# A change to a kernel

A Trainium2 kernel in raw Bass. Each change is traced through the code before it is run; then its result is given, and at the end why.

## The inputs

From the reference program:

~~~python
D_MODEL = 1024
BATCH = 1
SEQ = 256
DEPTH = 2
CHUNK = 64
Q_BLOCK = 128
D_MIX = D_MODEL
N_GROUPS = 4
GROUP_WIDTH = D_MIX // N_GROUPS
HEAD_DIM = 64
GROUP_HEADS = GROUP_WIDTH // HEAD_DIM
MLA_Q_LORA = D_MODEL // 4
MLA_KV_LORA = D_MODEL // 8
MLA_NOPE = HEAD_DIM
MLA_ROPE = HEAD_DIM // 2
MLA_V = HEAD_DIM
ROPE_BASE = 10000.0
DIFF_QK = HEAD_DIM // 2
IDX_HEADS = 8
IDX_DIM = 32
TOPK_MAX = 256
CONV_WIDTH = 3
NUM_BUCKETS = 32
MAX_DISTANCE = 128
N_BIAS_HEADS = 2 * GROUP_HEADS + GROUP_HEADS
NORM_EPS = 1e-6
NEG = -1e30
IN_COLS = sum(w for _, w in IN_SPLITS)
GRID_W = 64
CTX_LEN = 256
WIN_H = 8
WIN_W = 16
HD_A = 64
H_A = D_MODEL // 2 // HD_A
H_B = 4
DV_B = D_MODEL // 2 // H_B
DK_B = DV_B // 2
MLSTM_CHUNK = 64
HD_C = 128
H_C = D_MODEL // HD_C
KV_C = max(H_C // 4, 1)
ROPE_THETA = 10000.0
N_EXPERTS = 16
EXP_PER_GROUP = N_EXPERTS // N_GROUPS
TOP_K = 2
D_FF_EXPERT = D_MODEL // 2
N_EVEN = (DEPTH + 1) // 2
N_ODD = DEPTH // 2
D_MIX_2 = H_A * HD_A + H_B * DV_B
def setup_inputs(seed=0):
    out = dict(first_inputs(seed))
    for name, value in second_inputs(seed + 1).items():
        if name != "x":
            out[name + "_2"] = value
    return out
def setup_inputs(seed=0):
    import zlib
    import numpy as np
    out = dict(_drawn_inputs(seed))
    spreads = {}
    factors = {'mla_qa_g': 4.393,
     'mla_kva_g': 2.927,
     'na_q_norm_g_2': 4.927,
     'na_k_norm_g_2': 8.0,
     'na_rpb_2': 64.0,
     'gqa_q_norm_g_2': 8.0,
     'gqa_k_norm_g_2': 7.853}
    for name, (base, spread) in spreads.items():
        noise = np.random.default_rng([zlib.crc32(name.encode()), seed]).standard_normal(out[name].shape)
        drawn = base * np.exp(spread * noise) if base else spread * noise
        out[name] = __import__('jax').numpy.asarray(drawn.astype(out[name].dtype))
    for name, factor in factors.items():
        out[name] = (out[name] * factor).astype(out[name].dtype)
    return out
~~~

## The kernel

This version passes the check below. Parts that the changes do not touch are left out, as marked.

~~~python
import math
from contextlib import ExitStack
import numpy as np
import concourse.bass as bass
from concourse import mybir
F32 = mybir.dt.float32
ALU = mybir.AluOpType
ACT = mybir.ActivationFunctionType
AX = mybir.AxisListType.X
P = 128
D = 1024
KC = D // P
S = 256
T2 = 2 * S
# ... lines 15 to 17 left out
NEG = -1e30
GONE = -3e38
HEADS = 4
# ... lines 21 to 57 left out
for _n, _w in (("ident", P), ("rot1", P), ("rot2", P), ("halves", P), ("share", 1), ("ones", P), ("late", P), ("early", P),
# ... lines 59 to 79 left out
def constants():
    t = np.zeros((P, CONST_W), np.float32)
    def put(name, a):
        lo, hi = CONST[name]
        t[:a.shape[0], lo:hi] = a
    i = np.arange(P)
    put("ident", np.eye(P))
# ... lines 87 to 108 left out
    put("late", 1e30 * (i[:, None] > i[None, :]))
    put("early", 1e30 * (i[:, None] < i[None, :]))
    diag = np.where((i[:, None] < 64) & (i[None, :] >= 64), NEG, 0.0)
    put("chunk", np.concatenate([diag, np.zeros((P, P)), diag], 1))
# ... lines 113 to 136 left out
def build(nc, dr, const_d, out_d, bias_d, rpb_d, ada_d, xrow_d, yrow_d):
    with ExitStack() as ctx:
        def sb(name, shape):
            return ctx.enter_context(nc.sbuf_tensor(name, shape, F32))
        def sem(name):
            return ctx.enter_context(nc.semaphore(name))
# ... lines 143 to 175 left out
        def phase():
            at = [0]
            def take(*shape):
                n = int(np.prod(shape))
                lo = at[0]
                at[0] += n
                assert at[0] <= ARENA, at[0]
                v = arena[:, lo:lo + n]
                if len(shape) == 2:
                    v = v.rearrange("p (a b) -> p a b", a=shape[0])
                if len(shape) == 3:
                    v = v.rearrange("p (a b c) -> p a b c", a=shape[0], b=shape[1])
                return v
            return take
# ... lines 190 to 193 left out
        def cst(name, rows=P):
            lo, hi = CONST[name]
            return const[0:rows, lo:hi]
        ident = cst("ident")
# ... lines 198 to 207 left out
        widx = t1(NB, 8)
        shifted = t1(12 * S)
        t1 = phase()
        t1(12 * S + 2 * 512 + 768 + 256 + 1024 + 512 + 2048 + 5 * 512 + 256 + 16)
        conv_b, conv_c, conv_h = (t1(2, S) for _ in range(3))
        v_a, v_b, v_c = (t1(NB, S) for _ in range(3))
        relu = t1(2, 512)
        index = t1(3 * P)
        taken = t1(8)
        unsel = t1(3 * P)
        probs_m = t1(2, 3 * P)
        kr_and_ki = t1(2 * KC * P)
        kr_w = kr_and_ki[:, 0:KC * P].rearrange("p (k c) -> p k c", k=KC)
        ki_w = kr_and_ki[:, KC * P:].rearrange("p (k c) -> p k c", k=KC)
        o_sq = t1(2 * S)
        barred = kr_and_ki[:, 0:HEADS * 3 * P].rearrange("p (h k) -> p h k", h=HEADS)
        rel_row = arena[0:12, ARENA - 3 * P:ARENA]
        x_in = arena[:, 8192:8192 + 4096].rearrange("p (s b d) -> p s b d", s=2, b=NB)
        h1 = h_t[:, 0:KC * S].rearrange("p (c t) -> p c t", c=KC)
        y1 = h_t[:, KC * S:2 * KC * S].rearrange("p (c t) -> p c t", c=KC)
        h2 = h_t[:, :].rearrange("p (c t) -> p c t", c=KC)
        t2 = phase()
        nq_t, nk_t = t2(4, T2), t2(4, T2)
        nv = t2(4, 512)
        no_bias = t2(S)
        near = t2(NAH, 6 * GRID)
        head_sq = t2(2, T2)
        mq_t, mk_t = t2(2, T2), t2(2, T2)
        mv = t2(4, 4 * 129)
        near_raw = arena[:, ARENA - NAH * 6 * GRID:ARENA]
        t3 = phase()
        t3(4 * T2)
# ... lines 240 to 245 stand in the diff
        g_abs, g_soft = t3(4, 16), t3(4, 16)
        g_in, g_lf = t3(4, 36), t3(4, 36)
        row_store = sb("row_store", [P, 5, T2])
        i_row, f_row, s_row, c_row, m_row = (row_store[0:36, k, :] for k in range(5))
        ada_in = row_store[0:2 * 6 * KC, 0:DEPTH, :].rearrange("r l (q p) -> r l q p", q=4)
        col = t3(4, 2, 36)
        wgt_of = [t3(4, T2), h_t[:, 0:4 * T2].rearrange("p (j t) -> p j t", j=4)]
        qk_of = [t3(4, T2), h_t[:, 4 * T2:8 * T2].rearrange("p (j t) -> p j t", j=4)]
        den = sb("den", [P, 2, 2])
        t4 = phase()
        gq_t = t4(8, S)
        gk_t = t4(2, T2)
        gv = t4(4, S)
        g_sq = t4(2, T2)
        raw = t4(2, T2)
        rsin = t4(2, T2)
        yo_t = t4(8, S)
        t5 = phase()
        h_tok = t5(4, D)
        y_two = t5(4, D)
        x_rows = t5(D)
        xg_t = t5(KC, P)
        silu_t, act_s = t5(FF), t5(FF)
        act_t = t5(4, P)
        y_rows = t5(D)
        score, sel, pick, work = (t5(4, EXPERTS) for _ in range(4))
        spread = t5(4, EXPERTS)
        row_f = t5(2, 4)
        part = t5(2, 4)
        most = t5(1)
        logit_t = y_two[:, 0, 0:T2]
        count = t5(EXPERTS)
# ... lines 278 to 292 left out
        bank = {f: [ctx.enter_context(nc.psum_tensor(f"ps_{f}{i}", [P, 512], F32)) for i in range(2)] for f in FAM}
        filled = {f: sem(f"{f}_filled") for f in FAM}
        drained = {f: sem(f"{f}_drained") for f in FAM}
# ... lines 296 to 308 left out
        vector_step = sem("vector_step")
        scalar_step = sem("scalar_step")
        x_ready = sem("x_ready")
        sq_ready = sem("sq_ready")
        xn_ready = sem("xn_ready")
        h_ready = sem("h_ready")
        rep_ready = sem("rep_ready")
        lora_sq_ready = sem("lora_sq_ready")
        lora_ready = sem("lora_ready")
        krot_ready = sem("krot_ready")
        qrot_ready = sem("qrot_ready")
        relu_used = sem("relu_used")
        unsel_ready = sem("unsel_ready")
        barred_ready = sem("barred_ready")
        bias1_ready = sem("bias1_ready")
        rel_row_ready = sem("rel_row_ready")
        max_ready = sem("max_ready")
        probs_scaled = sem("probs_scaled")
        y_ready = sem("y_ready")
        ada_used = sem("ada_used")
        o_sq_ready = sem("o_sq_ready")
        lam_ready = sem("lam_ready")
        lam_exped = sem("lam_exped")
        cond_zeroed = sem("cond_zeroed")
        cond_ready = sem("cond_ready")
        ada_stored = [sem(f"ada_stored{i}") for i in range(2)]
        ada_loaded = [sem(f"ada_loaded{l}") for l in range(DEPTH)]
        ada_summed = sem("ada_summed")
        mod_ready = sem("mod_ready")
        near_ready = sem("near_ready")
        head_sq_ready = sem("head_sq_ready")
        head_ready = sem("head_ready")
        gate_abs_ready = sem("gate_abs_ready")
# ... lines 342 to 348 stand in the diff
        zeros_ready = sem("zeros_ready")
        zeroed = sem("zeroed")
        scattered = sem("scattered")
        x_loaded = sem("x_loaded")
        y_stored = sem("y_stored")
        gathered = [sem(f"gathered{t}") for t in range(4)]
        first_ready = sem("first_ready")
        part_ready = sem("part_ready")
        weighted = sem("weighted")
        mixed = sem("mixed")
        of_zeroed, of_weights, of_x, of_pe, of_act, of_dve, of_stored = (
            [sem(f"of_{n}{l}") for l in range(2)]
            for n in ("zeroed", "weights", "x", "pe", "act", "dve", "stored"))
        stream = []
        def k_cols(w, c0, n, k=KC):
            return w.rearrange("(k p) n -> p k n", p=P)[:, :, c0:c0 + n]
        def slot_view(buf, k, n, base=0):
            return ring[:, buf, base:base + k * n].rearrange("p (k n) -> p k n", k=k)
        def add(*parts):
            stream.append(parts)
        def modulation_weights(layer, lo, hi):
            for c in range(lo, hi):
                add(((0, KC, 256), k_cols(dr["ada_w_2"][layer], 256 * c, 256)))
        PROJ1 = [("a_cq", 256), ("a_ckv", 160), ("c_kidx", 40), ("c_qidx", 256), ("b_q", 256), ("b_k", 256),
                 ("b_v", 256), ("a_gate", 256), "uq", "ukv", ("b_gate", 256), ("c_q", 256), ("c_k", 256),
                 ("c_v", 256), "mod", ("c_gate", 256), ("d_b", 256), ("d_c", 256), ("d_h", 256), "mod", ("d_gate", 256)]
        for l in range(DEPTH):
            at = 12 * l
            for item in PROJ1:
                if item == "mod":
                    modulation_weights(0, at, at + 2)
                    at += 2
# ... lines 381 to 421 left out
        mark = {}
        slot_end = {}
        FIRST = EXPERTS * CAP[0]
        STEPS = 2 * HEADS
        BESIDE = range(STEPS - 2, STEPS + 4)
# ... lines 427 to 461 left out
        def _(pe):
            use = {f: 0 for f in FAM}
            slot = [0]
            def claim(f):
                k = use[f]
                use[f] += 1
                if k >= 2:
                    pe.wait_ge(drained[f], k - 1)
                return bank[f][k % 2]
            def weights():
# ... lines 472 to 479 left out
            def chain(out, pairs, ready=None):
                for i, (w, a) in enumerate(pairs):
                    if ready:
                        ready(i)
                    last = pe.matmul(out, w, a, start=(i == 0), stop=(i == len(pairs) - 1))
                return last
            def feature_major(h, n, t0=0, ready=None):
                buf = weights()
# ... lines 488 to 501 left out
            def token_major(h, blocks):
                buf = weights()
# ... lines 504 to 515 left out
            def norm(h, n):
# ... lines 517 to 519 left out
                def pairs(lo, hi):
                    for q in range(lo, hi):
# ... lines 522 to 524 left out
                    if hi == 4:
# ... lines 526 to 528 left out
            def quarter_sum(out, sq, k):
                q = 32 * (k % 4)
                return pe.matmul(out[q:q + 32, :], cst("ones")[:, 0:32], sq, start=(k < 4), stop=(k >= 4))
            def sum_quarters(n):
# ... lines 533 to 535 left out
                pe.matmul(b[:, 0:n], cst("share").to_broadcast([P, P]), root[:, 1, 0:n], start=True, stop=True
# ... lines 537 to 542 left out
            def out_projection(h, n, slot_out):
                for i in range(4):
                    slot_out(slot_view(weights(), KC, 256))
# ... lines 546 to 552 left out
            def x_turned(s):
                for c in range(0, KC, 2):
                    b = claim("turn")
                    for cc in range(2):
                        for t in range(NB):
                            lo = cc * S + t * P
                            last = pe.transpose(b[:, lo:lo + P], x_in[:, s, t, (c + cc) * P:(c + cc + 1) * P], ident)
# ... lines 560 to 563 left out
            pe.transpose(b[:, 0:ROWS_A], rows_a[0:ROWS_A, :], ident[0:ROWS_A, 0:ROWS_A]).then_inc(filled["turn"], 1)
            def later_setup():
                pe.wait_ge(later_loaded, SETUP_B)
                b = claim("proj")
                pe.matmul(b[0:12, 0:3 * P], rel_tab[:, :], cst("bucket", 32), start=True, stop=True
# ... lines 569 to 571 left out
                pe.transpose(b[:, 0:ADA_ROWS], rows_b[0:ADA_ROWS, :], ident[0:ADA_ROWS, 0:ADA_ROWS]).then_inc(filled["turn"], 1)
# ... lines 573 to 575 left out
            def modulation():
                b = claim("proj")
                for half in range(2):
                    w = slot_view(weights(), KC, 256)
# ... lines 580 to 592 left out
            def attention(units, beside=(), extra=None):
# ... lines 594 to 596 left out
                for i in range(n + 2):
                    if i < n:
                        units[i][0]()
                    if 1 <= i <= n:
# ... lines 601 to 604 left out
                        for j in range(nk):
                            last = pe.transpose(b[:, j * P:(j + 1) * P], probs[:, u % 2, j * P:(j + 1) * P], ident)
# ... lines 607 to 624 left out
            for l in range(DEPTH):
                feature_major(h1, S, ready=mixer_input())
                buf = weights()
# ... lines 628 to 634 left out
                buf = weights()
# ... lines 636 to 650 left out
                pe.matmul(b[:, 0:S], cst("rot1"), ckv_kr[:, 1, :], start=True, stop=True).then_inc(filled["outp"], 1)
                pe.wait_ge(lora_sq_ready, l + 1)
                b = claim("proj")
                chain(b[:, 0:S], [(cst("ones"), lora_sq[:, k, :]) for k in range(2)])
                chain(b[:, S:2 * S], [(cst("ones"), lora_sq[:, 2, :])]).then_inc(filled["proj"], 1)
# ... lines 656 to 669 left out
                if l == 0:
                    pe.wait_ge(bias_loaded, 16)
                    for h in range(0, 12, 2):
                        b = claim("proj")
                        chain(b[:, :], [(cst("flip"), shifted[:, h * S:(h + 2) * S])]).then_inc(filled["proj"], 1)
                    mark["bias"] = use["proj"]
# ... lines 676 to 678 left out
                buf = weights()
# ... lines 680 to 689 left out
                buf = weights()
# ... lines 691 to 703 left out
                pe.matmul(b[:, 0:S], cst("rot1"), qr_raw, start=True, stop=True).then_inc(filled["outp"], 1)
# ... lines 705 to 749 left out
                def subln():
                    pe.wait_ge(o_sq_ready, l + 1)
                    b = claim("proj")
                    chain(b[:, :], [(cst("halves"), o_sq)]).then_inc(filled["proj"], 1)
# ... lines 754 to 766 left out
            def modulation_turned(l):
                pe.wait_ge(ada_summed, l + 1)
                b = claim("outp")
                pe.transpose(b[:, 0:12 * KC], ada_in[:, l, 0, :], ident[0:12 * KC, 0:12 * KC]).then_inc(filled["outp"], 1)
# ... lines 771 to 773 left out
            for c in range(0, NAH * 6 * GRID, 512):
                b = claim("outp")
                chain(b[:, :], [(cst("flip"), near_raw[:, c:c + 512])]).then_inc(filled["outp"], 1)
# ... lines 777 to 779 left out
            def head_sums(sel, buf):
# ... lines 781 to 783 left out
                chain(b[:, :], [(cst(sel), buf[:, (head_n[0] - 1) % 2, :])]).then_inc(filled["proj"], 1)
                mark["head", head_n[0]] = use["proj"]
            for c in range(8):
                if c % 2 == 0:
                    w = slot_view(weights(), KC, 256)
# ... lines 789 to 800 left out
            w = slot_view(weights(), KC, 16)
# ... lines 802 to 839 left out
            attention(units, range(1, 3 * NAH, 4))
            feature_major(h2, T2)
            pe.wait_ge(gate_ready, 1)
            for g in (g_in, g_lf):
                b = claim("proj")
                for t in range(4):
                    last = pe.matmul(b[0:36, t * P:(t + 1) * P], g[:, t, :], ident, start=True, stop=True)
                last.then_inc(filled["proj"], 1)
            mark["rows"] = use["proj"]
            token_major(h2, 4)
            token_major(h2, 4)
            feature_major(h2, T2)
            feature_major(h2, T2)
            k_m = use["proj"]
            pe.wait_ge(scan_ready, 1)
            b = claim("proj")
            for t in range(4):
                for q, r in enumerate((c_row, s_row)):
                    lo = (2 * t + q) * 36
                    last = pe.matmul(b[:, lo:lo + 36], r[:, t * P:(t + 1) * P], ident[0:36, 0:36], start=True, stop=True)
            last.then_inc(filled["proj"], 1)
            got("proj", k_m)
            step_done = {}
            def products(h):
                p0 = 64 * (h % 2)
                for j in range(4):
                    q0 = 0 if j < NB else S
                    b = claim("proj")
                    chain(b[:, q0:T2], [(mk_t[p0:p0 + 64, h // 2, j * P:(j + 1) * P], mq_t[p0:p0 + 64, h // 2, q0:T2])]
                          ).then_inc(filled["proj"], 1)
                mark["qk", h] = use["proj"]
            def running_max(i):
# ... lines 872 to 884 stand in the diff
                pe.wait_ge(wgt_masked, i + 1)
                for i0 in (0, 2):
                    b = claim("outp")
                    for t in (i0, i0 + 1):
                        last = chain(b[:, (t - i0) * 129:(t - i0 + 1) * 129],
                                     [(wgt_of[i % 2][:, j, t * P:(t + 1) * P], mv[:, j, h * 129:(h + 1) * 129])
                                      for j in SEEN[d][t]])
                    last.then_inc(filled["outp"], 1)
# ... lines 893 to 903 stand in the diff
                if 0 <= h < HEADS and i % 2 == 0:
                    got("outp", mark["pv", 2 * h + 1])
                    b = claim("turn")
                    for t in range(4):
                        last = pe.transpose(b[:, t * P:(t + 1) * P], hacc[:, t, h * P:(h + 1) * P], ident)
                    last.then_inc(filled["turn"], 1)
                    mark["hturn", h] = use["turn"]
                if h >= 1 and i % 2 == 0:
                    head_sums("ones", head_sq)
                if i in BESIDE:
                    modulation()
            pe.wait_ge(head_ready, 12)
            def slot_out(w):
                for c in range(2):
                    b = claim("outp")
                    chain(b[:, :], [(w[:, k, c * P:(c + 1) * P], nq_t[:, k, :] if k < 4 else ym_t[:, k - 4, :])
                                    for k in range(KC)]).then_inc(filled["outp"], 1)
            mark["x_even"] = use["outp"] + 8
            out_projection(h2, T2, slot_out)
            def experts(l):
                n = T2 if l == 0 else S
                t0 = T2 - n
                h = h_t[:, 0:KC * n].rearrange("p (c t) -> p c t", c=KC)
                ready = mixer_input()
                b = claim("proj")
                for k in range(KC):
                    q = 32 * (k % 4)
                    ready(k)
                    last = pe.matmul(b[q:q + 32, 0:n], router_w[:, k, :], h[:, k, :], start=(k < 4), stop=(k >= 4))
                last.then_inc(filled["proj"], 1)
                k_logit = use["proj"]
                for t in range(n // P):
                    for c in range(0, KC, 4):
                        b = claim("proj")
                        for j in range(4):
                            last = pe.transpose(b[:, j * P:(j + 1) * P], h[:, c + j, t * P:(t + 1) * P], ident)
                        last.then_inc(filled["proj"], 1)
                    if t == 0:
                        got("proj", k_logit)
                        b = claim("proj")
                        for u in range(n // P):
                            last = pe.matmul(b[:, u * EXPERTS:(u + 1) * EXPERTS], logit_t[:, u * P:(u + 1) * P],
                                             cst("quarters"), start=True, stop=True)
# ... lines 947 to 951 left out
                else:
                    for t in range(NB):
                        for c in range(0, KC, 4):
                            b = claim("proj")
                            for j in range(4):
                                last = pe.transpose(b[:, j * P:(j + 1) * P], x_t[:, c + j, S + t * P:S + (t + 1) * P], ident)
                            last.then_inc(filled["proj"], 1)
                    for c in range(0, KC, 4):
                        b = claim("proj")
                        for j in range(4):
                            g = mod[:, l, 5 * KC + c + j, 0:1].to_broadcast([P, P])
                            last = pe.matmul(b[:, j * P:(j + 1) * P], g, ident, start=True, stop=True)
# ... lines 964 to 968 left out
                chain(b[:, 0:ne], [(cst("before"), chosen)])
                chain(b[:, ne:2 * ne], [(cst("ones"), chosen)]).then_inc(filled["score"], 1)
# ... lines 971 to 992 left out
                def rows_turned(e):
                    pe.wait_ge(x_loaded, 16 * (EXPERTS - 1) * l + 16 * e)
                    for q in range(2):
                        b = bank["turn"][(t0 + q) % 2]
                        for j in range(4):
                            turned = (b[:, j * cap:(j + 1) * cap], x_rows[0:cap, (4 * q + j) * P:(4 * q + j + 1) * P],
                                      ident[0:cap, 0:cap])
# ... lines 1000 to 1026 left out
                def act_turned(e):
                    pe.wait_ge(drained["score"], s0 + 1 + 2 * e)
                    b = bank["score"][(s0 + 1) % 2]
                    for j in range(wide // P):
                        last = pe.transpose(b[:, j * P:(j + 1) * P], act_s[:, j * P:(j + 1) * P], ident)
# ... lines 1032 to 1072 left out
                with pe.If(pe.value_load(most_i[0:1, l:l + 1], min_val=0, max_val=n) > CAP[l]):
                    wv = [slot_view((n0 + c) % RING, 4, FF) for c in range(RING)]
                    def tile(i, first=False):
                        pe.wait_ge(of_weights[l], 96 + 96 * i)
                        pe.wait_ge(of_x[l], 16 + 16 * i)
                        for q in range(2):
                            for j in range(4):
                                last = pe.transpose(bank["turn"][q][:, j * P:(j + 1) * P],
                                                    x_rows[:, (4 * q + j) * P:(4 * q + j + 1) * P], ident)
# ... lines 1082 to 1087 left out
                        for j in range(4):
                            last = pe.transpose(bank["score"][1][:, j * P:(j + 1) * P], act_s[:, j * P:(j + 1) * P], ident)
# ... lines 1090 to 1102 left out
                for t in range(n // P if l == 0 else 0):
                    pe.wait_ge(mixed, 4 * l + t + 1)
                    for c in range(0, KC, 4):
                        b = claim("turn")
                        for j in range(4):
                            last = pe.transpose(b[:, j * P:(j + 1) * P], h_tok[:, t, (c + j) * P:(c + j + 1) * P], ident)
# ... lines 1109 to 1121 left out
            for c in range(6):
                if c < 4:
                    feature_major(h2, S, S, ready if c == 0 else None)
                else:
                    if c == 4:
                        w = slot_view(weights(), KC, 256)
# ... lines 1128 to 1136 left out
                chain(b[:, :], [(cst("rot2"), raw[:, c % 2, :])]).then_inc(filled["outp"], 1)
# ... lines 1138 to 1163 left out
        def _(act):
            use = {f: 0 for f in FAM}
            steps = [0]
            def take(f):
                k = use[f]
                use[f] += 1
                act.wait_ge(filled[f], k + 1)
                return bank[f][k % 2]
# ... lines 1172 to 1175 left out
            def evac(out, func=ACT.Copy, n=512, **kw):
                b = take("proj")
# ... lines 1178 to 1186 left out
            def rms_root(n):
                evac(root[:, 1, 0:n], n=n)
                evac(root[:, 0, 0:n], ACT.Sqrt, n, scale=1.0 / D, bias=EPS)
# ... lines 1190 to 1195 left out
            def later_setup():
                b = take("proj")
                act.activation(rel_row, b[0:12, 0:3 * P], ACT.Copy).then_inc(drained["proj"], 1)
                act.wait_ge(lam_ready, 1)
                act.activation(lam_exp[:, :], lam_sum[:, :], ACT.Exp).then_inc(lam_exped, 1)
# ... lines 1201 to 1212 left out
            def softmax(regions, maps=1, sign=1.0):
# ... lines 1214 to 1217 left out
                for m in range(maps):
                    b = take("score")
# ... lines 1220 to 1222 left out
                    for r, (lo, hi) in enumerate(regions):
                        q = 2 * m + r
                        ins = act.activation(dst[:, lo:hi], b[:, lo:hi], ACT.Exp, scale=sign, bias=negmax[:, u % 2, q:q + 1],
# ... lines 1226 to 1236 left out
            for l in range(DEPTH):
# ... lines 1238 to 1245 left out
                b = take("proj")
                act.activation(kidx_t, b[:, 0:S], ACT.Copy)
                act.activation(widx.rearrange("p a b -> p (a b)"), b[:, S:S + 16], ACT.Copy, scale=IDX_SCALE
# ... lines 1249 to 1252 left out
                b = take("proj")
                act.activation(root[:, 0, 0:S], b[:, 0:S], ACT.Sqrt, scale=1.0 / 256, bias=EPS)
                act.activation(root[:, 0, S:2 * S], b[:, S:2 * S], ACT.Sqrt, scale=1.0 / 128, bias=EPS
                               ).then_inc(drained["proj"], 1)
                evac(bq_t, scale=DIFF_SCALE)
                for j in range(8):
# ... lines 1259 to 1261 left out
                    b = take("score")
# ... lines 1263 to 1271 left out
                evac(qn_t, scale=MLA_SCALE)
                evac(qr_raw, n=S, scale=MLA_SCALE)
# ... lines 1274 to 1276 left out
                evac(sq_t, scale=DSA_SCALE)
# ... lines 1278 to 1286 left out
                warm_up(ACT.Exp)
                two = [(0, P), (P, 3 * P)]
                for i in range(3 * HEADS):
# ... lines 1290 to 1296 left out
                    if i == 2 * HEADS - 1:
                        evac(root[:, 0, :], ACT.Sqrt, scale=1.0 / 64, bias=EPS)
# ... lines 1299 to 1302 left out
            def shift(h, l, which, n):
                for i, s in enumerate((1, 0) if n == T2 else (0,)):
                    for c in range(KC):
# ... lines 1306 to 1308 left out
                        ins = act.activation(v, v, ACT.Identity, scale=gain[:, l, which, s, c:c + 1],
                                             bias=mod[:, l, 24 * which + c, s:s + 1])
# ... lines 1311 to 1316 left out
            def head_root(i, width, scale=True):
                if i >= 2:
                    act.wait_ge(head_ready, i - 1)
                evac(root[:, i % 2, :], ACT.Sqrt, scale=1.0 / width if scale else 1.0, bias=EPS if scale else EPS * width)
# ... lines 1321 to 1323 left out
            for c in range(9):
                if c < 8:
                    b = take("proj")
# ... lines 1327 to 1337 left out
            for c in range(2):
                evac(mq_t[:, c, :], scale=64 ** -0.5)
            warm_up(ACT.Exp)
# ... lines 1341 to 1345 left out
            step(act.activation(g_soft, g_abs, ACT.Exp, scale=-1.0))
            act.activation(g_soft, g_soft, ACT.Ln, bias=1.0).then_inc(gate_soft_ready, 1)
            for c in range(2):
                evac(mk_t[:, c, :])
            for r in (i_row, f_row):
                b = take("proj")
                act.activation(r, b[0:36, :], ACT.Copy).then_inc(drained["proj"], 1)
            mv4 = mv.rearrange("p b (h c) -> p b h c", h=HEADS)
            for s in range(2):
                for t in (0, 2):
                    b = take("proj")
                    act.activation(mv4[:, t:t + 2, 2 * s:2 * s + 2, 0:P],
                                   b[:, :].rearrange("p (b h c) -> p b h c", b=2, h=2), ACT.Copy
                                   ).then_inc(drained["proj"], 1)
            for c in range(4):
                evac(mo_t[:, c, :], ACT.Sigmoid)
            b = take("proj")
            bv = b[:, 0:288].rearrange("p (t q r) -> p t q r", t=4, q=2)
            act.activation(col[:, :, 0, :], bv[:, :, 0, :], ACT.Copy)
            act.activation(col[:, :, 1, :], bv[:, :, 1, :], ACT.Exp, scale=-1.0).then_inc(drained["proj"], 1)
            act.wait_ge(drained["proj"], use["proj"])
            def products(h):
                if h >= 2:
                    act.wait_ge(wgt_masked, 2 * h - 2)
                for j in range(4):
                    q0 = 0 if j < NB else S
                    b = take("proj")
                    act.activation(qk_of[h % 2][:, j, q0:T2], b[:, q0:T2], ACT.Copy).then_inc(drained["proj"], 1)
            def weights(i):
                h, d = i // 2, i % 2
                r = 32 * d + h
                wgt = wgt_of[i % 2]
                if i >= 2:
# ... lines 1379 to 1391 stand in the diff
            for i in range(STEPS + 4):
                h = i // 2 - 1
                if h >= 1 and i % 2 == 1:
                    head_root(8 + h - 1, P)
                if i - 1 in BESIDE:
                    modulation_out()
                if i + 1 < STEPS:
                    if (i + 1) % 2 == 0:
                        products((i + 1) // 2)
                    weights(i + 1)
                if 0 <= h < HEADS and i % 2 == 1:
                    act.wait_ge(drained["turn"], mark["hturn", h])
                    head_square(ym_t[:, h, :], head_sq)
            modulation_out()
            def experts(l, wait):
                n = T2 if l == 0 else S
                h = h_t[:, 0:KC * n].rearrange("p (c t) -> p c t", c=KC)
                squares(h, T2 - n, n, wait)
                rms_root(n)
                shift(h, l, 1, n)
                warm_up(ACT.Sigmoid)
                evac(logit_t[:, 0:n], n=n)
                for t in range(n // P):
                    for c in range(0, KC, 4):
                        b = take("proj")
                        act.activation(h_tok[:, t, :].rearrange("p (k a) -> p k a", k=KC)[:, :, 16 * c:16 * c + 64],
                                       b[:, :].rearrange("p (a k) -> p k a", k=KC), ACT.Copy).then_inc(drained["proj"], 1)
                    if t == 0:
                        evac(score[:, 0:n // P, :], ACT.Sigmoid, n // P * EXPERTS)
                if l == 1:
                    for t in range(NB):
                        for c in range(0, D, 512):
                            evac(out_tok[:, t, c:c + 512])
# ... lines 1425 to 1478 left out
                for t in range(n // P):
                    act.wait_ge(gathered[t], 32 * l + 32)
                    act.activation(h_tok[:, t, :], h_tok[:, t, :], ACT.Identity, scale=part[:, 0, t:t + 1]
# ... lines 1482 to 1488 left out
            for c in range(6):
                b = take("proj")
# ... lines 1491 to 1494 left out
                act.activation(raw[:, c % 2, :], b[:, :], ACT.Identity, scale=vec[:, row:row + 1]
# ... lines 1496 to 1499 left out
            warm_up(ACT.Exp)
# ... lines 1501 to 1505 left out
        def _(dve):
            use = {f: 0 for f in FAM}
            steps = [0]
            def take(f):
                k = use[f]
                use[f] += 1
                dve.wait_ge(filled[f], k + 1)
                return bank[f][k % 2]
# ... lines 1514 to 1517 left out
            def turn_copy(out, n=512, rows=P):
                b = take("turn")
# ... lines 1520 to 1528 left out
            def x_turned(s):
                for c in range(0, KC, 2):
                    b = take("turn")
# ... lines 1532 to 1563 left out
            def attention(units, extra=None):
                n = len(units)
                base = unit[0]
                for i in range(n + 2):
                    if 1 <= i <= n:
                        regions, maps, nk, _, scale, _ = units[i - 1]
# ... lines 1570 to 1575 left out
                        if maps == 2:
                            step(dve.tensor_scalar(inv[:, par, 2:4], inv[:, par, 2:4], scale, None, ALU.mult))
                        for r, (lo, hi) in enumerate(regions):
                            ins = dve.tensor_scalar(pr[:, lo:hi], pr[:, lo:hi], inv[:, par, r:r + 1], None, ALU.mult)
                            if maps == 2:
                                step(ins)
                                ins = dve.scalar_tensor_tensor(out=pr[:, lo:hi], in0=probs_m[:, par, lo:hi],
                                                               scalar=inv[:, par, 2 + r:3 + r], in1=pr[:, lo:hi],
                                                               op0=ALU.mult, op1=ALU.add)
                        ins.then_inc(probs_scaled, 1)
                    if i < n:
# ... lines 1587 to 1589 left out
                        for m in range(maps):
                            b = take("score")
                            for r, (lo, hi) in enumerate(regions):
                                q = 2 * m + r
                                most = negmax[:, par, q:q + 1]
                                if callable(lowest):
                                    mask, scale = lowest(m, r)
                                    s = b[:, lo:hi]
                                    if len(mask.shape) == 3:
                                        s = s.rearrange("p (a b) -> p a b", a=2)
                                    ins = dve.tensor_tensor_reduce(out=s, in0=s, in1=mask, scale=scale, scalar=-GONE,
                                                                   op0=ALU.add, op1=ALU.min, accum_out=most)
                                elif lowest:
                                    ins = dve.tensor_reduce(most, b[:, lo:hi], AX, ALU.min)
                                else:
                                    ins = dve.tensor_reduce(most, b[:, lo:hi], AX, ALU.max, negate=True)
# ... lines 1606 to 1611 left out
                    if i >= 2:
                        units[i - 2][3](take("outp")).then_inc(drained["outp"], 1)
                unit[0] += n
            def rotate(dst, src, b, ready):
                step(dve.tensor_tensor(dst, src, cst("cos1"), ALU.mult))
                dve.tensor_tensor(rstd[:, 0:S], b[:, 0:S], cst("sin1"), ALU.mult).then_inc(drained["outp"], 1)
# ... lines 1618 to 1620 left out
            for l in range(DEPTH):
# ... lines 1622 to 1625 left out
                for i, (dst, n, lo) in enumerate(((kr_w, 160, P), (ki_w, 40, 0))):
                    m = first_slot[l * 35 + 1 + i]
                    dve.wait_ge(ring_loaded[m % RING], landed[m])
                    src = slot_view(m % RING, KC, n)[:, :, lo:lo + 32].unsqueeze(2).to_broadcast([P, KC, 4, 32])
# ... lines 1630 to 1632 left out
                b = take("outp")
# ... lines 1634 to 1643 left out
                for t in range(NB):
                    kn = (t + 1) * P
                    lo = 0 if t == 0 else P
                    for g in range(4):
                        idx_n += 1
                        dve.wait_ge(drained["score"], mark["score0", l] + idx_n - 8 * l)
                        for j in range(2):
                            first = g == 0 and j == 0
                            ins = dve.scalar_tensor_tensor(out=index[:, lo:lo + kn],
                                                           in0=relu[:, (idx_n - 1) % 2, j * kn:(j + 1) * kn],
                                                           scalar=widx[:, t, g + 4 * j:g + 4 * j + 1],
                                                           in1=cst("chunk")[:, lo:lo + kn] if first else index[:, lo:lo + kn],
# ... lines 1656 to 1661 left out
                for lo, hi in ((0, P), (P, 3 * P)):
                    for _ in range(TOPK // 8):
                        step(dve.max(taken, index[:, lo:hi]))
                        step(dve.match_replace(index[:, lo:hi], taken, index[:, lo:hi], GONE))
                dve.tensor_scalar(unsel, index, -2e38, NEG, ALU.is_gt, ALU.mult).then_inc(unsel_ready, 1)
                b = take("outp")
                dve.wait_ge(drained["proj"], mark["qr", l])
                rotate(qrot, qr_raw, b, qrot_ready)
                if l == 0:
                    dve.wait_ge(drained["proj"], mark["bias"])
# ... lines 1672 to 1696 left out
                units += [(two, 1, 3, gated(0, h, 0), None, table(cst("chunk"))) for h in range(HEADS)]
# ... lines 1698 to 1713 left out
                for c in range(0, KC, 2):
                    b = take("outp")
# ... lines 1716 to 1730 left out
            def modulation(l):
                b = take("outp")
                bias = ada_b[:, l * 6 * KC:(l + 1) * 6 * KC].unsqueeze(1).to_broadcast([P, 2, 6 * KC])
                dve.tensor_tensor(mod[:, l, :, :].rearrange("p j s -> p s j"),
                                  b[:, 0:12 * KC].rearrange("p (s j) -> p s j", s=2), bias, ALU.add
# ... lines 1736 to 1758 left out
            outside = cst("outside").unsqueeze(1).to_broadcast([P, 8, GRID])
            for c in range(0, NAH * 6, 8):
                b = take("outp")
# ... lines 1762 to 1772 left out
            b = take("outp")
            dve.tensor_tensor(g_raw, b[:, 0:64].rearrange("p (t g) -> p t g", t=4),
                              gate_b[:, :].unsqueeze(1).to_broadcast([P, 4, 16]), ALU.add).then_inc(drained["outp"], 1)
# ... lines 1776 to 1810 left out
            step(dve.tensor_tensor(c_row, i_row, s_row, ALU.subtract))
            step(dve.tensor_tensor_scan(m_row[fw, :], c_row[fw, :], c_row[fw, :], NEG, ALU.max, ALU.max))
            step(dve.tensor_tensor_scan(m_row[bw, 0:S][:, ::-1], c_row[bw, 0:S][:, ::-1], c_row[bw, 0:S][:, ::-1], NEG,
                                        ALU.max, ALU.max))
            step(dve.tensor_tensor_scan(m_row[bw, S:T2][:, ::-1], c_row[bw, S:T2][:, ::-1], c_row[bw, S:T2][:, ::-1],
                                        m_row[bw, 0:1], ALU.max, ALU.max))
            dve.tensor_tensor(s_row, s_row, m_row, ALU.add).then_inc(scan_ready, 1)
            def weights(i):
                h, d = i // 2, i % 2
                dve.wait_ge(drained["score"], mark["weights", i])
                if d == 0:
                    dve.wait_ge(drained["proj"], mark["qk", h])
                for j, lo, hi in [(j, j, j + 1) for j in range(4)] + RANGES[d]:
                    v = wgt_of[i % 2][:, j, lo * P:hi * P]
                    ins = dve.tensor_tensor(v, v, qk_of[h % 2][:, j, lo * P:hi * P], ALU.mult)
                ins.then_inc(wgt_masked, 1)
            def outputs(i):
                h, d = i // 2, i % 2
                r = 32 * d + h
                for i0 in (0, 2):
                    b = take("outp")
                    nd = den[:, 0, :]
                    step(dve.tensor_copy(nd, b[:, P:P + 130:129]))
                    step(dve.scalar_tensor_tensor(out=nd, in0=nd, scalar=-1.0, in1=nd, op0=ALU.mult, op1=ALU.max))
                    step(dve.tensor_tensor(nd, nd, col[:, i0:i0 + 2, 1, r], ALU.max))
                    step(dve.reciprocal(den[:, 1, :], nd))
                    for t in (i0, i0 + 1):
                        num = b[:, (t - i0) * 129:(t - i0) * 129 + P]
                        dst = hacc[:, t, h * P:(h + 1) * P]
                        if d == 0:
                            ins = dve.tensor_scalar(dst, num, den[:, 1, t - i0:t - i0 + 1], None, ALU.mult)
                        else:
                            ins = dve.scalar_tensor_tensor(out=dst, in0=num, scalar=den[:, 1, t - i0:t - i0 + 1],
# ... lines 1844 to 1854 stand in the diff
                if 0 <= h < HEADS and i % 2 == 0:
                    turn_copy(ym_t[:, h, :])
                if h >= 1 and i % 2 == 1:
                    h -= 1
                    head_rstd(8 + h)
                    step(dve.scalar_tensor_tensor(out=ym_t[:, h, :], in0=ym_t[:, h, :], scalar=col_of("ml_g", h),
                                                  in1=rstd[:, :], op0=ALU.mult, op1=ALU.mult))
                    dve.tensor_tensor(ym_t[:, h, :], ym_t[:, h, :], mo_t[:, h, :], ALU.mult).then_inc(head_ready, 1)
            def add_gated(b, c, l, j, streams):
                for i, s in streams:
                    t = slice(T2 - S, T2) if s == 0 else slice(0, S)
                    ins = dve.scalar_tensor_tensor(out=x_t[:, c, t], in0=b[:, i * S:(i + 1) * S],
                                                   scalar=mod[:, l, j + c, s:s + 1], in1=x_t[:, c, t],
                                                   op0=ALU.mult, op1=ALU.add)
                return ins
            BOTH = [(0, 1), (1, 0)]
            for c in range(KC):
                add_gated(take("outp"), c, 0, 2 * KC, BOTH).then_inc(drained["outp"], 1)
            def experts(l):
                n = T2 if l == 0 else S
                nb = n // P
                h = h_t[:, 0:KC * n].rearrange("p (c t) -> p c t", c=KC)
                normalise(h, n)
                if l == 0:
                    modulation_sum(1)
                dve.wait_ge(drained["proj"], mark["router", l])
                sc, se, pk, wk = (t[:, 0:nb, :] for t in (score, sel, pick, work))
                g4 = lambda t: t.rearrange("p b (g e) -> p (b g) e", g=4)
                step(dve.tensor_tensor(se, sc, router_b[:, :].unsqueeze(1).to_broadcast([P, nb, EXPERTS]), ALU.add))
                ps = pair[:, 0:4 * nb, :]
                sg = g4(se)
                dve.tensor_tensor(ps[:, :, 0:3], sg[:, :, 0:3], sg[:, :, 1:4], ALU.add)
                dve.tensor_tensor(ps[:, :, 3:5], sg[:, :, 0:2], sg[:, :, 2:4], ALU.add)
# ... lines 1888 to 1891 left out
                rank = cst("rank")
                def first_largest(src, out, w):
                    bc = lambda t: t.unsqueeze(2).to_broadcast([P, nb, w])
                    rk = rank[:, EXPERTS - w:EXPERTS].unsqueeze(1).to_broadcast([P, nb, w])
# ... lines 1896 to 1901 left out
                gb = gp.rearrange("p b g -> p (b g)").unsqueeze(2).to_broadcast([P, 4 * nb, 4])
# ... lines 1903 to 1912 left out
                b = take("score")
# ... lines 1914 to 1923 left out
                for t in range(nb):
                    ins = dve.tensor_scalar(pick_first[:, t, :], cst("slot"), first_place[:, t:t + 1], None, ALU.is_equal)
                ins.then_inc(first_ready, 1)
                tmp = scratch[:, 0:nb, :]
                step(dve.tensor_tensor(sp, wk, cst(f"base{l}").unsqueeze(1).to_broadcast([P, nb, EXPERTS]), ALU.add))
                for s in range(MORE[l] // EXPERTS):
                    if s == 0:
                        step(dve.scalar_tensor_tensor(out=tmp, in0=wk, scalar=float(CAP[l]),
                                                      in1=cst(f"over{l}").unsqueeze(1).to_broadcast([P, nb, EXPERTS]),
# ... lines 1933 to 1947 left out
                dve.tensor_tensor(part[:, :, 0:nb], part[:, :, 0:nb], tq.unsqueeze(1).to_broadcast([P, 2, nb]), ALU.mult
# ... lines 1949 to 1961 left out
                    dve.tensor_tensor(act_s[:, 0:wide], silu_t[:, 0:wide], bank["score"][s0 % 2][:, 0:wide], ALU.mult
                                      ).then_inc(drained["score"], 1)
                def product_turned(e):
                    dve.wait_ge(filled["score"], s0 + 2 + 2 * e)
                    dve.tensor_copy(act_t.rearrange("p c t -> p (c t)")[:, 0:wide], bank["score"][(s0 + 1) % 2][:, 0:wide]
                                    ).then_inc(drained["score"], 1)
# ... lines 1968 to 1991 left out
                        dve.tensor_tensor(act_s, silu_t, bank["score"][0][:, :], ALU.mult).then_inc(of_dve[l], 1)
                        dve.wait_ge(of_pe[l], 3 + 4 * i)
                        dve.tensor_copy(act_t.rearrange("p c t -> p (c t)"), bank["score"][1][:, :]
                                        ).then_inc(of_dve[l], 1)
# ... lines 1996 to 2000 left out
                if l == 0:
                    for t in range(nb + 1):
                        if t < nb:
                            mix(t).then_inc(mixed, 1)
                        if t >= 1:
                            lo = (t - 1) * P
                            s = 1 if lo < S else 0
                            for c in range(0, KC, 4):
                                b = take("turn")
# ... lines 2010 to 2021 left out
            cos2 = cst("cos2").unsqueeze(1).to_broadcast([P, 2, S])
            sin2 = cst("sin2").unsqueeze(1).to_broadcast([P, 2, S])
            for c in range(6):
                dve.wait_ge(drained["proj"], mark["raw", c])
                b = take("outp")
# ... lines 2027 to 2034 left out
                else:
                    lat = slice(S, T2)
                    dve.tensor_tensor(rs[:, lat], b[:, lat], cst("sin2"), ALU.mult).then_inc(drained["outp"], 1)
                    dve.wait_ge(drained["outp"], use["outp"])
                    step(dve.tensor_tensor(r[:, lat], r[:, lat], cst("cos2"), ALU.mult))
# ... lines 2040 to 2049 left out
            for c in range(0, KC, 2):
                b = take("outp")
# ... lines 2052 to 2058 left out
        def _(pool):
# ... lines 2060 to 2064 left out
            def modulation_rows(lo, hi):
                for k in range(lo, hi):
# ... lines 2067 to 2104 left out
            pool.dma_start(first, zeros[0:CAP[0], :].unsqueeze(1).to_broadcast([CAP[0], EXPERTS, D])).then_inc(zeroed, 16)
# ... lines 2106 to 2212 left out
def kernel(**inputs):
# ... lines 2214 to 2222 left out
    bias = nc.dram_tensor("bias_rows", (12, 3 * P), F32, kind="Internal").ap()
    rpb = nc.dram_tensor("rpb_rows", (2 * NAH * 6, 2 * GRID), F32, kind="Internal").ap()
    ada = nc.dram_tensor("modulation_parts", (DEPTH, 2, 4, 6 * D), F32, kind="Internal").ap()
    rows = [nc.dram_tensor(n, (EXPERTS * CAP[0] + max(MORE) * P, D), F32, kind="Internal").ap() for n in ("expert_in", "expert_out")]
    build(nc, {n: aps[f"in_{n}"] for n in INPUTS}, aps["const_table"], out, bias, rpb, ada, *rows)
    r = run(nc, [arrays], core_ids=[0])
    return r.results[0]["out_0"]
~~~

## The check

Each version is built for the chip and then run in the instruction-level simulator with its race detector on. The run must end, and the outputs must be finite and agree with the reference within bounds. A version can fail by a data race, a semaphore race, a deadlock, NaN or inf, wrong values, a read of memory that it has not written, or a refusal by the build. The simulator fills memory that was never written with NaN and refuses most reads of bytes that still belong to an earlier tile.

## Change 1, to the kernel above

~~~diff
--- before.py
+++ after.py
@@ -240,6 +240,7 @@
         ym_t = t3(4, T2)
         mo_t = t3(4, T2)
         hacc = t3(4, 512)
+        diag = t3(2, T2)
         t3 = phase()
         t3(4 * T2 * 3 + S + NAH * 6 * GRID + 2 * T2 + 4 * T2 + 4 * 4 * 129)
         g_raw = t3(4, 16)
@@ -342,7 +343,7 @@
         gate_soft_ready = sem("gate_soft_ready")
         gate_ready = sem("gate_ready")
         scan_ready = sem("scan_ready")
-        wgt_ready = sem("wgt_ready")
+        diag_ready = sem("diag_ready")
         wgt_masked = sem("wgt_masked")
         chosen_ready = sem("chosen_ready")
         row_ready = sem("row_ready")
@@ -872,13 +873,8 @@
                 h, d = i // 2, i % 2
                 r = 32 * d + h
                 pick_row = ident[0:36, r:r + 1].to_broadcast([36, P])
-                tri = cst("early" if d else "late").unsqueeze(1).to_broadcast([P, 4, P])
                 b = claim("score")
                 chain(b[:, :], [(pick_row, m_row)]).then_inc(filled["score"], 1)
-                b = claim("score")
-                chain(b[:, :].rearrange("p (a b) -> p a b", a=4),
-                      [(pick_row, m_row.rearrange("p (a b) -> p a b", a=4)), (ident, tri)]
-                      ).then_inc(filled["score"], 1)
                 mark["weights", i] = use["score"]
             def weighted_values(i):
                 h, d = i // 2, i % 2
@@ -893,11 +889,12 @@
                 mark["pv", i] = use["outp"]
             products(0)
             running_max(0)
+            running_max(1)
             for i in range(STEPS + 4):
-                if i + 1 < STEPS:
-                    if (i + 1) % 2 == 0:
-                        products((i + 1) // 2)
-                    running_max(i + 1)
+                if i + 1 < STEPS and (i + 1) % 2 == 0:
+                    products((i + 1) // 2)
+                if i + 2 < STEPS:
+                    running_max(i + 2)
                 if i < STEPS:
                     weighted_values(i)
                 h = i // 2 - 1
@@ -1379,13 +1376,12 @@
                     act.wait_ge(filled["outp"], mark["pv", i - 2])
                 b = take("score")
                 for j, lo, hi in RANGES[d]:
-                    ins = act.activation(wgt[:, j, lo * P:hi * P], b[:, lo * P:hi * P], ACT.Exp, scale=-1.0,
-                                         bias=col[:, j, 0, r:r + 1])
-                ins.then_inc(drained["score"], 1)
-                b = take("score")
+                    act.activation(wgt[:, j, lo * P:hi * P], b[:, lo * P:hi * P], ACT.Exp, scale=-1.0,
+                                   bias=col[:, j, 0, r:r + 1])
+                act.wait_ge(diag_ready, i + 1)
                 for j in range(4):
-                    ins = act.activation(wgt[:, j, j * P:(j + 1) * P], b[:, j * P:(j + 1) * P], ACT.Exp, scale=-1.0,
-                                         bias=col[:, j, 0, r:r + 1])
+                    ins = act.activation(wgt[:, j, j * P:(j + 1) * P], diag[:, i % 2, j * P:(j + 1) * P], ACT.Exp,
+                                         scale=-1.0, bias=col[:, j, 0, r:r + 1])
                 ins.then_inc(drained["score"], 1)
             products(0)
             weights(0)
@@ -1844,11 +1840,20 @@
                                                            in1=dst, op0=ALU.mult, op1=ALU.add)
                     ins.then_inc(drained["outp"], 1)
                     dve.wait_ge(drained["outp"], use["outp"])
-            use["score"] += 2 * STEPS
+            def diagonal(i):
+                if i >= 2:
+                    dve.wait_ge(drained["score"], mark["weights", i - 2])
+                tri = cst("early" if i % 2 else "late").unsqueeze(1).to_broadcast([P, 4, P])
+                four = lambda t: t.rearrange("p (a b) -> p a b", a=4)
+                dve.tensor_tensor(four(diag[:, i % 2, :]), four(take("score")[:, :]), tri, ALU.add).then_inc(diag_ready, 1)
+            diagonal(0)
+            diagonal(1)
             weights(0)
             for i in range(STEPS + 4):
                 if i + 1 < STEPS:
                     weights(i + 1)
+                if i + 2 < STEPS:
+                    diagonal(i + 2)
                 if i < STEPS:
                     outputs(i)
                 h = i // 2 - 1
~~~

### Trace

1. The diff in order.
- `diag = t3(2, T2)`: 1024 fp32 per partition, after `hacc` in the third phase.
- Semaphore `wgt_ready` is replaced by `diag_ready`.
- PE `running_max(i)`: the second "score" claim (row plus triangle) is removed, leaving one bank per step.
- PE loop: `running_max(1)` before the loop, then `running_max(i + 2)`.
- ACT `weights(i)`: one `take("score")`; off-diagonal Exp reads the bank, diagonal Exp reads `diag[:, i % 2]` after `diag_ready`; one `drained["score"]` increment.
- DVE: `use["score"] += 2 * STEPS` goes; `diagonal(i)` takes the bank, adds `tri`, writes `diag` and increments `diag_ready`; calls at 0, 1 and then `i + 2`.

2. Place of `diag`. The phase starts with `t3(4 * T2)` = 2048 floats; `ym_t`, `mo_t` and `hacc` are 2048 each, so `hacc` ends at 8192 and `diag` is 8192..9216. In `t2`: nq 0..2048, nk ..4096, nv ..6144, `no_bias` ..6400. With NAH = 8 and GRID = 64 (from H_A and GRID_W), `near` is 6400..9472 and `head_sq` starts at 9472. The second `t3` skip sums to 6144+256+3072+1024+2048+2064 = 14608, so `g_raw` and `wgt_of[0]` lie above; `wgt_of[1]` is in `h_t`. `diag` therefore overlaps only `near` among these. `near` serves neighbourhood attention, which ends before the scan; its masks are DVE operands of `tensor_tensor_reduce`. Before `diagonal(0)` DVE has gone through `scan_ready`, and `filled["score"]` for step 0 comes from PE after `scan_ready`. No live `near` read is printed past that. Later `x_rows` of `t5` sits at 8192..9216; its loads serve the experts, after the last `diag` read. The place of `zeros` is in left-out lines and is not guessed.

3. Counts. PE claims one "score" bank per step, so 8 over STEPS = 8. ACT takes 8 and increments `drained` 8 times. DVE `take`s 8, which replaces 16 skipped for the former two banks per step. All three counters advance by 8, so the experts' later takes still line up. `mark["weights", i]` is set after the one claim, hence `drained` at that mark means ACT has finished step i.

4. Is the double buffer `diag[:, i % 2]` safe? `diagonal(2)` waits `drained["score"]` at `mark["weights", 0]`; that increment is on ACT's last diagonal Exp of step 0, which reads slot 0. ACT's read waits `diag_ready` at `i + 1`; only DVE increments it, once per step and in order. Middle trip i = 5: slot 1, wait for step 3, value 6 at ACT. Last i = 7: wait for step 5, value 8. The slot closes both ways.

5. May PE overwrite a bank DVE still reads? `running_max(2)` claims the bank of step 0 and waits for ACT's drain of step 0. ACT issued that after `act.wait_ge(diag_ready, 1)`, which fires when the DVE add of step 0 completes. The earlier off-diagonal reads of ACT precede the drain on a strict FIFO queue. PE's reuse is ordered after both readers.

6. Deadlock by hand. PE fills 0 and 1. DVE does `diagonal(0)`, `diagonal(1)`, then `weights(0)`. ACT does `weights(0)`: bank 0, `diag_ready` 1, drain 1. PE at i = 0 fills step 2, then waits `wgt_masked` 1, which DVE supplies. DVE at i = 0: `weights(1)` needs ACT step 1 (bank filled, `diag_ready` 2), `diagonal(2)` needs PE's step 2, `outputs(0)` needs PE's `weighted_values(0)`. At i = 1 PE runs `products(1)`, which ACT copies in its i = 1 trip before `weights(2)`; `weights(2)` needs `pv` 0 and `diag_ready` 3, both from trip 0.
Middle trip i = 4: PE's `running_max(6)` needs ACT step 4, issued in ACT trip 3, whose `products(2)` matches PE's trip 3. `head_sums` at PE i = 4 is consumed by `head_root` at ACT i = 5, ahead of `products(3)`, the same "proj" order on both sides. Last: i = 5 fills step 7; at i = 6 no more fills or diagonals. No cycle appears.

7. Arithmetic. Formerly the diagonal blocks held `m_row` plus `ident` times `tri` in PSUM; now the add is on DVE. The triangle is "early" for odd i and "late" for even, matching `d = i % 2`. Masked entries become about 1e30 and Exp with `scale=-1.0` gives 0. Values are unchanged to rounding.

8. Operand legality. The DVE add has one PSUM tensor input and one SBUF constant, fp32, SBUF output; the Trainium skill allows at most one PSUM tensor input on VectorE, so this holds. Both views are [P, 4, P]. ACT's diagonal Exp reads SBUF fp32 with a per-partition bias.

9. Two readers of one bank. Formerly each of these "score" banks had, in these steps, one reader, ACT. Now ACT `b = take("score")` and DVE `four(take("score")[:, :])` use the same k, so the same bank. Both waits are `filled["score"]` >= k + 1. Is there an order between the ACT range reads and the DVE read? ACT's `act.wait_ge(diag_ready, i + 1)` comes after the range activations:
~~~python
act.activation(wgt[:, j, lo * P:hi * P], b[:, lo * P:hi * P], ACT.Exp, scale=-1.0,
act.wait_ge(diag_ready, i + 1)
~~~
so it orders only the diagonal Exps. DVE's waits in `diagonal(i)` concern step i - 2 and `filled`, never ACT's range reads of step i.

10. Does that matter when both only read? For step 0 both engines are released by the one increment of `running_max(0)`: DVE reads all 512 columns on 128 partitions, ACT the off-diagonal columns of the same bank and quadrants. The Trainium skill's PSUM page says ScalarE-read against VectorE-read on one bank and quadrant raises `PSUM_COLLISION` and returns wrong data, at the same or disjoint columns. For step i + 2 DVE tends to read earlier, in its trip i, while ACT reads in its trip i + 1, yet no semaphore enforces this. The pair is unordered on every step. An ordinary memory race needs a write, and there is none here; the conflict rests on the bank rule.

11. Weighing. Space, counts, slot reuse, progress, values and operands close in steps 2 to 8. The one fault found is step 9: ACT and DVE read one PSUM bank with nothing between them, most exposed at step 0. The forecast is a PSUM bank conflict, reported as a data race; the remaining doubt is whether two reads are reported, in which case nothing else found would fail.

Verdict before the run: it fails with a data race (chance of passing: 42 in 100).

### Result

The version failed with a data race.

~~~text
PsumBankConflict: PSUM bank conflict (core 0): Activation READ(ps_score0) and the earlier DVE READ(ps_score0) both use PSUM bank 2, partitions 0-31, and nothing orders them: the earlier instruction is DVE instruction #698 and engine Activation is only synchronized with DVE instructions through #697.
Prior Instruction I-7220 : DVE TensorTensor wait:S[score_filled]>=73 out=[dt.float32@arena_set+8192:[[20400, 128], [1, 512]]] in=[dt.float32@ps_score0_set:[[512, 128], [1, 512]], dt.float32@const_set+641:[[3233, 128], [0, 4], [1, 128]]] op=AluOpType.add  update:S[diag_ready]++1
Current Instruction I-5381 : ACT Activation wait:S[score_filled]>=73 out=[dt.float32@arena_set+15504:[[20400, 128], [1, 384]]] in=[dt.float32@ps_score0_set+128:[[512, 128], [1, 384]], dt.float32@arena_set+15088:[[20400, 128], [1, 1]], -1, 0] func=ActivationFunctionType.Exp 
~~~

## Trying a fix

Step 9 found it. Bank 2 is `ps_score0`; DVE #698 is the `diagonal` add, the Activation is the 384-column range read. Both wait only for `score_filled` 73, and ACT is synchronized only through #697. ACT needs `diag_ready` before its range reads.

~~~diff
--- before.py
+++ after.py
@@ -1376,8 +1376,8 @@
                     act.wait_ge(filled["outp"], mark["pv", i - 2])
                 b = take("score")
+                act.wait_ge(diag_ready, i + 1)
                 for j, lo, hi in RANGES[d]:
                     act.activation(wgt[:, j, lo * P:hi * P], b[:, lo * P:hi * P], ACT.Exp, scale=-1.0,
                                    bias=col[:, j, 0, r:r + 1])
-                act.wait_ge(diag_ready, i + 1)
                 for j in range(4):
                     ins = act.activation(wgt[:, j, j * P:(j + 1) * P], diag[:, i % 2, j * P:(j + 1) * P], ACT.Exp,
~~~

Every ACT read of a score bank now follows the DVE add of that step, and PE refills the bank only after ACT's drain. No count or space changes. `diagonal(i)` needs PE's fill and the drain of step i - 2, never ACT step i, so the earlier wait closes no cycle. The remaining doubt is a hidden fault over the place of `diag`, such as a left-out user of 8192..9216. A pass is likely. Chance of passing: 88 in 100.

The patched version passed the check.

The run confirms that the moved wait removes the conflict and, in the simulator, that no cycle or second fault appears; the patched version was not run on a chip. The patch cures the fault. It gives up only the freedom of ACT's range Exps to start before the DVE add of the same step. The forecast's doubt about a left-out user of 8192..9216 did not show as a failure in the check.

## Why change 1 failed

The deciding rule is on the Trainium skill's PSUM page: two engines may not use one bank and quadrant at once, reads included. In these steps the original kernel had no second reader of these banks; DVE only skipped the count with `use["score"] += 2 * STEPS`. On a chip, overlapping reads would raise `PSUM_COLLISION`, status 1004, and mostly return wrong data.

The trace in hindsight. The forecast was right. Step 9 decided it, by setting the two `take("score")` calls side by side and noting that the wait on `diag_ready` follows the range Exps; step 10 tied it to the bank rule and picked step 0, which the message bears out: ACT's bias at `arena_set+15088` is the first element of `col`, so h and d are 0.

The message settles the doubt in step 11 over whether two reads are reported. The pass of the patched version, with only the wait moved, leaves no failure in the simulator from the space, counts, slots or progress of steps 2 to 6.

Step 2's account of who reads `near` rests partly on left-out lines. No second fault was named.

To carry over. When a change gives a PSUM bank a second reader on another engine and both read the same 32-partition quadrant, check that waits order every pair of their reads there, in either direction, each complete before the other starts. A wait placed only before the use of the derived buffer does not do that. A shared `filled` wait releases both and orders neither.
